# A change to a kernel

A Trainium2 kernel in raw Bass. Each change is traced through the code before it is run; then its result is given, and at the end why.

## The inputs

From the reference program:

~~~python
D_MODEL = 1024
BATCH = 1
SEQ = 256
DEPTH = 1
N_HEADS = 8
HEAD_DIM = 64
ATTN_WIDTH = N_HEADS * HEAD_DIM
ATTN_SCALE = HEAD_DIM ** -0.5
IDX_HEADS = 8
IDX_DIM = 64
IDX_SCALE = (IDX_HEADS ** -0.5) * (IDX_DIM ** -0.5)
TOPK_MAX = 256
Q_BLOCK = 128
CONV_CH = 512
CONV_WIDTH = 31
N_BRANCH = 2
N_BUCKETS = 32
MAX_DISTANCE = 128
N_EXPERTS = 32
TOP_K_EXPERTS = 4
D_EXPERT = 1024
SWIGLU_LIMIT = 7.0
SWIGLU_ALPHA = 1.702
PLE_DIM = 256
LN_EPS = 1e-5
DEEPNORM_ALPHA = (2 * DEPTH) ** 0.25
DEEPNORM_BETA = (8 * DEPTH) ** -0.25
IN_SPLITS = [ATTN_WIDTH, ATTN_WIDTH, ATTN_WIDTH, IDX_HEADS * IDX_DIM, IDX_DIM, IDX_HEADS,
             2 * CONV_CH, D_MODEL, D_MODEL]
IN_COLS = sum(IN_SPLITS)
kernel_name = "hybrid_dsa_conformer_moe_block"
_drawn_inputs = setup_inputs
def setup_inputs(seed: int = 0) -> dict:
    key = jax.random.key(seed)
    ks = jax.random.split(key, 26)
    f32 = jnp.float32
    def nrm(k, shape, fan_in, scale=1.0):
        return jax.random.normal(k, shape, f32) * (scale * fan_in ** -0.5)
    def small(k, shape, s=0.02):
        return jax.random.normal(k, shape, f32) * s
    L = DEPTH
    return {
        "x": jax.random.normal(ks[0], (BATCH, SEQ, D_MODEL), f32),
        "p": jax.random.normal(ks[1], (DEPTH, BATCH, SEQ, PLE_DIM), f32),
        "w_in": nrm(ks[2], (L, D_MODEL, IN_COLS), D_MODEL),
        "b_in": small(ks[3], (L, IN_COLS)),
        "w_o_attn": nrm(ks[4], (L, ATTN_WIDTH, D_MODEL), ATTN_WIDTH),
        "w_dw": nrm(ks[5], (L, CONV_WIDTH, CONV_CH), CONV_WIDTH),
        "b_dw": small(ks[6], (L, CONV_CH)),
        "conv_ln_g": 1.0 + small(ks[7], (L, CONV_CH)),
        "conv_ln_b": small(ks[8], (L, CONV_CH)),
        "w_o_conv": nrm(ks[9], (L, CONV_CH, D_MODEL), CONV_CH),
        "w_out": nrm(ks[10], (L, D_MODEL, D_MODEL), D_MODEL, DEEPNORM_BETA),
        "ln1_g": 1.0 + small(ks[11], (L, D_MODEL)),
        "ln1_b": small(ks[12], (L, D_MODEL)),
        "w_router": nrm(ks[13], (L, D_MODEL, N_EXPERTS), D_MODEL),
        "b_router": small(ks[14], (L, N_EXPERTS), 0.01),
        "w_gate_up": nrm(ks[15], (L, N_EXPERTS, D_MODEL, 2 * D_EXPERT), D_MODEL),
        "b_gate_up": small(ks[16], (L, N_EXPERTS, 2 * D_EXPERT)),
        "w_down": nrm(ks[17], (L, N_EXPERTS, D_EXPERT, D_MODEL), D_EXPERT, DEEPNORM_BETA),
        "b_down": small(ks[18], (L, N_EXPERTS, D_MODEL)),
        "w_ple_gate": nrm(ks[19], (L, D_MODEL, D_MODEL), D_MODEL),
        "w_ple_proj": nrm(ks[20], (L, PLE_DIM, D_MODEL), PLE_DIM, DEEPNORM_BETA),
        "ln2_g": 1.0 + small(ks[21], (L, D_MODEL)),
        "ln2_b": small(ks[22], (L, D_MODEL)),
        "rel_bias": small(ks[23], (N_BUCKETS, N_HEADS), 0.5),
    }
def setup_inputs(seed=0):
    import zlib
    import numpy as np
    out = dict(_drawn_inputs(seed))
    spreads = {}
    factors = {'b_dw': 3.281,
     'conv_ln_g': 4.217,
     'conv_ln_b': 4.547,
     'b_router': 3.382,
     'b_gate_up': 8.0,
     'b_down': 6.627,
     'ln2_g': 2.748,
     'ln2_b': 2.828}
    for name, (base, spread) in spreads.items():
        noise = np.random.default_rng([zlib.crc32(name.encode()), seed]).standard_normal(out[name].shape)
        drawn = base * np.exp(spread * noise) if base else spread * noise
        out[name] = __import__('jax').numpy.asarray(drawn.astype(out[name].dtype))
    for name, factor in factors.items():
        out[name] = (out[name] * factor).astype(out[name].dtype)
    return out
~~~

## The kernel

This version passes the check below. Parts that the changes do not touch are left out, as marked.

~~~python
import concourse.bass as bass
from concourse import mybir
from contextlib import ExitStack
import math
import numpy as np
D, S, P = 1024, 256, 128
NT = S // P
KD = D // P
H, HD = 8, 64
TOPK = min(256, S // 4)
IDX_SCALE = (8 ** -0.5) * (64 ** -0.5)
CW, CC = 31, 512
NB = 32
# ... lines 14 to 27 stand in the diff
NS = 12
ES = 16
# ... lines 30 to 39 left out
UNROLL = 4
assert UNROLL * CPE % ES == 0
TILES = ["qi"] * 4 + ["q"] * 4 + ["k"] * 4 + ["a", "a", "g", "g"] * 2 + ["ga"] * 8 + ["gc"] * 8
def rel_bucket_onehot():
    dist = (S - 1) - np.arange(S + P)
    d = np.maximum(dist, 1).astype(np.float32)
    large = 16 + (np.log(d / np.float32(16)) / np.float32(math.log(128 / 16)) * np.float32(16)).astype(np.int32)
    bucket = np.where(dist < 16, dist, np.minimum(large, NB - 1))
# ... lines 48 to 54 stand in the diff
    def up(self, k=1):
        self.n += k
        return self.n
def program(nc, x, xT, pT, w_in, bT, bki, b_in, w_oa, w_oc, w_out, dwT, convT, ln1g, ln1b, w_r, b_r,
            w_gu, bguT, w_dn, b_dn, w_pg, w_pp, ln2g, ln2b, relb, onehot, passes, out, table):
    F32, I32, U32 = mybir.dt.float32, mybir.dt.int32, mybir.dt.uint32
    ALU, ACT, AX = mybir.AluOpType, mybir.ActivationFunctionType, mybir.AxisListType
    ctx = ExitStack()
    with ctx:
        def sb(name, shape, dt=F32):
            return ctx.enter_context(nc.sbuf_tensor(name, shape, dt))
        def sem(name):
            return ctx.enter_context(nc.semaphore(name))
        ring = sb("ring", [P, NS, SLOT])
        arena = sb("arena", [P, 27400])
        bank = [ctx.enter_context(nc.psum_tensor(f"bank{i}", [P, 512], F32)) for i in range(8)]
        def view(at, n):
            return arena[:, at:at + n]
        x1 = view(0, 2048).rearrange("p (t d) -> p t d", t=NT)
# ... lines 74 to 92 left out
        amask = view(23672, 384)
        relu = view(24056, 768).rearrange("p (b s) -> p b s", b=2)
# ... lines 95 to 103 stand in the diff
        mean = view(9216, 256)
        std = view(22904, 256)
# ... lines 106 to 110 left out
        sg = view(o + 4096, 512).rearrange("p (f c) -> p f c", f=8)
        act_sb = view(o + 4608, 512).rearrange("p (f c) -> p f c", f=8)
# ... lines 113 to 124 stand in the diff
        bki_sb = view(o + 136, 1)
        dw = view(o + 137, 124).rearrange("p (a j) -> p a j", a=4)
# ... lines 127 to 132 left out
        mv = view(o + 353, 4).rearrange("p (t h) -> p t h", t=NT)
# ... lines 134 to 137 left out
        NEP = NE + 2
        mask = view(o + 392, NT * NEP).rearrange("p (t e) -> p t e", t=NT)
        gate = view(o + 460, NT * NEP).rearrange("p (t e) -> p t e", t=NT)
        slot1 = view(o + 528, NT * NEP).rearrange("p (t e) -> p t e", t=NT)
# ... lines 142 to 144 left out
        selg = view(o + 1204, 512).rearrange("p (q t h c) -> p q t h c", q=2, t=NT, h=2)
        need = view(o + 1716, 1)[0:MORE, :]
# ... lines 147 to 159 stand in the diff
        e_in = [sem(f"expert_slot{i}_in") for i in range(ES)]
        arrived = [sem(f"slot{i}_arrived") for i in range(NS)]
        chunk_used = sem("chunk_used")
# ... lines 163 to 165 left out
        tab_out, hankel_in, ln_in = sem("tab_out"), sem("hankel_in"), sem("ln_in")
# ... lines 167 to 189 left out
        xt_done, x1T_out = sem("x1T_done"), sem("x1T_out")
        rl_done, rl_shift, rl_exp = sem("rl_done"), sem("rl_shift"), sem("rl_exp")
# ... lines 192 to 197 stand in the diff
        first_zero, first_rows = sem("first_zero"), sem("first_rows")
        sgt_done, g2_out, gu_done, h_out = sem("sgt_done"), sem("g2_out"), sem("gu_done"), sem("h_out")
        comb_done, t_done, t_read = sem("comb_done"), sem("t_done"), sem("t_read")
        sw_biased, sw_summed, sw_prod = sem("sw_biased"), sem("sw_summed"), sem("sw_prod")
        sig_in, sig_out, act_ready = sem("sig_in"), sem("sig_out"), sem("act_ready")
# ... lines 203 to 248 left out
        with nc.Block() as block:
# ... lines 250 to 264 left out
            def _(g):
# ... lines 266 to 270 left out
                g.memset(ones, 1.0).then_inc(consts, 1)
                g.memset(epsc, EPS).then_inc(consts, 1)
# ... lines 273 to 279 stand in the diff
                g.wait_ge(pool_chain, 3)
                g.affine_select(out=ident, in_=ident, compare_op=ALU.not_equal, fill=1.0, base=0,
                                pattern=[[-1, P]], channel_multiplier=1).then_inc(consts, 1)
                g.affine_select(out=flip, in_=flip, compare_op=ALU.not_equal, fill=1.0, base=-(P - 1),
                                pattern=[[1, P]], channel_multiplier=1).then_inc(consts, 1)
                g.affine_select(out=upper, in_=upper, compare_op=ALU.is_gt, fill=0.0, base=0,
                                pattern=[[1, P]], channel_multiplier=-1).then_inc(consts, 1)
# ... lines 287 to 292 left out
                g.affine_select(out=score[:, 0:P], in_=score[:, 0:P], compare_op=ALU.is_ge, fill=BELOW,
                                base=0, pattern=[[-1, P]], channel_multiplier=1).then_inc(score_masked, 1)
                g.affine_select(out=score[:, P:3 * P], in_=score[:, P:3 * P], compare_op=ALU.is_ge, fill=BELOW,
                                base=P, pattern=[[-1, S]], channel_multiplier=1).then_inc(score_masked, 1)
                g.wait_ge(chosen, 1)
                g.affine_select(out=amask[:, 0:P], in_=amask[:, 0:P], compare_op=ALU.is_ge, fill=NEG,
                                base=0, pattern=[[-1, P]], channel_multiplier=1).then_inc(amask_ready, 1)
                g.affine_select(out=amask[:, P:3 * P], in_=amask[:, P:3 * P], compare_op=ALU.is_ge, fill=NEG,
                                base=P, pattern=[[-1, S]], channel_multiplier=1).then_inc(amask_ready, 1)
            @block.tensor
            def _(pe):
# ... lines 304 to 441 left out
                for t in range(NT):
                    pe.wait_ge(x1_ready, t + 1)
                    for k in range(KD):
                        mm = pe.transpose(bank[2 * t + k // 4][:, (k % 4) * P:(k % 4 + 1) * P],
                                          x1[:, t, k * P:(k + 1) * P], ident)
# ... lines 447 to 452 left out
                    mm.then_inc(rl_done, 1)
                pe.wait_ge(mask_ready, 2)
# ... lines 455 to 461 stand in the diff
                mm.then_inc(cum_done, 1)
                pe.wait_ge(more_ready, 1)
                pe.matmul(bank[4][0:MORE, 0:1], upper[0:MORE, 0:MORE], need, start=True, stop=True).then_inc(rank_done, 1)
                pe.wait_ge(more_ready, 2)
                pe.matmul(bank[5][0:1, 0:LIST], expert_no, place, start=True, stop=True)
                pe.matmul(bank[5][0:1, LIST:LIST + 1], need, ones[0:MORE, 0:1], start=True, stop=True
                          ).then_inc(list_done, 1)
            @block.scalar
            def _(a):
# ... lines 471 to 474 left out
                a.dma_start(bwi, b_in[WI0:WI0 + 8].partition_broadcast(P)).then_inc(small_in, 16)
                a.dma_start(pass_c, passes).then_inc(small_in, 16)
                a.dma_start(vb, b_in[V0:V0 + 512].partition_broadcast(P)).then_inc(late_in, 16)
# ... lines 478 to 480 left out
                a.dma_start(br, b_r.partition_broadcast(P)).then_inc(late_in, 16)
# ... lines 482 to 484 left out
                a.activation(tab_sb[:, :], bank[7][0:H, 0:S + P], ACT.Identity).then_inc(tab_ready, 1)
                a.wait_ge(small_in, 16 * 4)
                cnt = Tally()
                def evac(dst, func, bias, scale=1.0):
                    n = cnt.n
                    a.wait_ge(tile_done, n + 1)
                    a.activation(dst, bank[n % 4][:, 0:S], func, bias=bias, scale=scale).then_inc(tile_out, 1)
# ... lines 492 to 495 left out
                a.activation(kiT, bank[6][:, 0:S], ACT.Identity, bias=bki_sb).then_inc(wi_out, 1)
# ... lines 497 to 529 left out
                for h in range(H):
# ... lines 531 to 536 left out
                    a.activation(pT_h[:, h % 2, :], bank[4 + h % 2][:, 0:3 * P], ACT.Identity).then_inc(pt_out, 1)
                    if h % 2 == 1:
                        a.wait_ge(pv_done, h + 1)
                        a.activation(attnT[:, h // 2, :], bank[6 + (h // 2) % 2][:, 0:S], ACT.Identity
# ... lines 541 to 547 stand in the diff
                    a.wait_ge(pple_done, j + 1)
                    a.activation(pple[:, j // 2, (j % 2) * 512:(j % 2) * 512 + 512], bank[6 + j % 2][:, :], ACT.Identity
                                 ).then_inc(pple_out, 1)
                a.wait_ge(conv_ready, 1)
                a.dma_start(lnb1, ln1b.partition_broadcast(P)).then_inc(ln_in, 16)
                for t in range(NT):
                    a.wait_ge(var1, t + 1)
                    a.activation(rstd[:, t:t + 1], mv[:, t, 1:2], ACT.Sqrt, bias=epsc).then_inc(std1, 1)
# ... lines 556 to 567 left out
            def _(v):
                c = Tally()
                v.wait_ge(small_in, 16 * 4)
                nc.vector.tensor_scalar(bq, bT_sb[:, 4:8], 0.125, None, ALU.mult).then_inc(bq_ready, 1)
                v.wait_ge(wi_done, 2)
                nc.vector.tensor_tensor(wsc, bank[7][:, 0:16].rearrange("p (t h) -> p t h", t=NT),
                                        bwi.unsqueeze(1).to_broadcast([P, NT, 8]), ALU.add).then_inc(v_chain, 1)
                v.wait_ge(v_chain, c.up())
                nc.vector.tensor_scalar(wsc, wsc, IDX_SCALE, None, ALU.mult).then_inc(wi_out, 1)
# ... lines 577 to 601 left out
                nc.vector.tensor_scalar(amask, rest, -3.2e38, NEG, ALU.is_gt, ALU.mult).then_inc(chosen, 1)
                v.wait_ge(late_in, 16 * 6)
                for n in range(4):
                    j, t = n // 2, n % 2
                    v.wait_ge(v_done, n + 1)
                    nc.vector.tensor_tensor(v_sb[:, t, j * 256:(j + 1) * 256], bank[4 + 2 * j + t][:, 0:256],
                                            vb[:, j * 256:(j + 1) * 256], ALU.add).then_inc(v_out, 1)
# ... lines 609 to 614 left out
                for t, (lo, n) in enumerate(((0, P), (P, S))):
                    nc.vector.tensor_reduce(mx[:, t, :], logit[:, :, lo:lo + n], AX.X, ALU.max).then_inc(v_chain, 1)
                    v.wait_ge(v_chain, c.up())
                    nc.vector.tensor_scalar(mx[:, t, :], mx[:, t, :], -1.0, None, ALU.mult).then_inc(max_ready, 1)
                v.wait_ge(consts, 11)
                for a in range(2):
                    v.wait_ge(tile_out, 16 + 4 * a)
                    nc.vector.tensor_tensor(u_sb[:, 2 * a:2 * a + 2, CW - 1:U], cy[:, 2 * a:2 * a + 2, :],
                                            cg[:, 2 * a:2 * a + 2, :], ALU.mult).then_inc(v_chain, 1)
                v.wait_ge(v_chain, c.up(2))
                for a in range(4):
                    nc.vector.tensor_scalar(cy[:, a, :], u_sb[:, a, 0:S], dw[:, a, 0:1], cv[:, 0, a:a + 1],
                                            ALU.mult, ALU.add).then_inc(v_chain, 1)
                c.up(4)
                base = c.n
                with v.Fori(1, CW) as j:
                    for a in range(4):
                        v.wait_ge(v_chain, base - 7 + a + j * 4)
                        nc.vector.scalar_tensor_tensor(cy[:, a, :], u_sb[:, a, bass.ds(j, S)], dw[:, a, bass.ds(j, 1)],
                                                       cy[:, a, :], ALU.mult, ALU.add).then_inc(v_chain, 1)
                v.wait_ge(v_chain, c.up(4 * (CW - 1)))
                nc.vector.sem_inc(conv_y, 1)
# ... lines 637 to 644 left out
                nc.vector.tensor_scalar(mean, bank[7][:, 0:S], 1.0 / CC, None, ALU.mult).then_inc(v_chain, 1)
                v.wait_ge(v_chain, c.up())
                nc.vector.tensor_tensor(cy[:, :, :], cy[:, :, :], mean.unsqueeze(1).to_broadcast([P, 4, S]),
                                        ALU.subtract).then_inc(centred, 1)
                def merge(n):
                    v.wait_ge(y_done, n + 1)
                    b = bank[n % 4][:, 0:S]
                    if n < 8:
                        nc.vector.tensor_tensor(merged[:, n, :], b, sga[:, n, :], ALU.mult).then_inc(y_out, 1)
                    else:
                        m = n - 8
                        nc.vector.tensor_tensor(sgc[:, m, :], b, sgc[:, m, :], ALU.mult).then_inc(y_out, 1)
# ... lines 657 to 662 left out
                nc.vector.tensor_tensor(cy[:, :, :], cy[:, :, :], std.unsqueeze(1).to_broadcast([P, 4, S]),
                                        ALU.mult).then_inc(v_chain, 1)
                v.wait_ge(v_chain, c.up())
                for a in range(4):
                    nc.vector.tensor_scalar(cy[:, a, :], cy[:, a, :], cv[:, 1, a:a + 1], cv[:, 2, a:a + 1],
                                            ALU.mult, ALU.add).then_inc(norm_ready, 1)
                for n in range(8):
                    merge(n)
                    if n == 3:
                        v.wait_ge(csig_ready, 1)
                        v.wait_ge(norm_ready, 4)
                        nc.vector.tensor_tensor(cy[:, :, :], cy[:, :, :], cg[:, :, :], ALU.mult).then_inc(conv_ready, 1)
# ... lines 675 to 677 left out
                for t in range(NT):
                    v.wait_ge(mix_done, 1 + 4 * t)
                    for j in range(2):
                        nc.vector.scalar_tensor_tensor(res[:, t, j * 512:(j + 1) * 512], x_sb[:, t, j * 512:(j + 1) * 512],
                                                       ALPHA, bank[4 + 2 * t + j][:, :], ALU.mult, ALU.add
                                                       ).then_inc(v_chain, 1)
                        v.wait_ge(v_chain, c.up())
                        nc.vector.bn_stats(stats[:, t, j, :], res[:, t, j * 512:(j + 1) * 512]).then_inc(v_chain, 1)
                        c.up()
                    v.wait_ge(v_chain, c.n)
                    nc.vector.bn_aggr(mv[:, t, :], stats[:, t, :, :]).then_inc(var1, 1)
                    v.wait_ge(std1, t + 1)
# ... lines 690 to 696 stand in the diff
                                                   ALU.mult, ALU.add).then_inc(x1_ready, 1)
                for t in range(NT):
                    v.wait_ge(rl_done, t + 1)
                    nc.vector.tensor_tensor(rl[:, t, :], bank[4 + t][:, 0:NE], br, ALU.add).then_inc(v_chain, 1)
# ... lines 701 to 717 left out
                nc.vector.tensor_tensor(gate[:, :, 0:NE], rl[:, :, :], mask[:, :, 0:NE], ALU.mult).then_inc(v_chain, 1)
                v.wait_ge(v_chain, c.up())
                nc.vector.tensor_reduce(rstd[:, 0:2], gate[:, :, 0:NE], AX.X, ALU.add).then_inc(v_chain, 1)
# ... lines 721 to 723 left out
                nc.vector.tensor_tensor(gate[:, :, 0:NE], gate[:, :, 0:NE],
                                        rstd[:, 0:2].unsqueeze(2).to_broadcast([P, NT, NE]), ALU.mult
                                        ).then_inc(v_chain, 1)
                c.up()
                v.wait_ge(cum_done, 1)
                for t in range(NT):
# ... lines 730 to 735 stand in the diff
                nc.vector.tensor_scalar(place, iota_e[0:MORE, 0:LIST], bank[4][0:MORE, 0:1], need, ALU.is_equal, ALU.mult
                                        ).then_inc(more_ready, 1)
                v.wait_ge(list_done, 1)
                nc.vector.tensor_copy(more[:, :], bank[5][0:1, 0:LIST + 1])
        def gather(pe):
            for k in range(KD):
                for t in range(NT):
                    mm = pe.matmul(bank[4 + k // 4][:, (k % 4) * P:(k % 4 + 1) * P], x1[:, t, k * P:(k + 1) * P],
                                   sel[:, t, :, :], start=(t == 0), stop=(t == NT - 1))
            return mm
        def gate_up(pe, w, k, q, done=None):
            a = (k % 2) * CAP
            for n in BANK_ORDER:
                mm = pe.matmul(bank[n][a:a + CAP, :], XT[:, k, q, :], w[:, n * 512:(n + 1) * 512],
# ... lines 750 to 755 stand in the diff
                for f in range(4):
                    at = g * 1024 + (4 * hh + f) * P
                    mm = pe.transpose(bank[4 + 2 * hh + g][:, f * P:(f + 1) * P], hsb[:, at:at + P], ident)
            return mm
        def down(pe, w, f, kk):
            a = (f % 2) * CAP
            for n in range(2):
                mm = pe.matmul(bank[6 + n][a:a + CAP, :], act_sb[:, f, :], w[:, kk * 1024 + n * 512:kk * 1024 + (n + 1) * 512],
                               start=(f < 2), stop=(f >= 6))
            return mm
# ... lines 766 to 772 left out
        def swiglu(v, e, hh, n):
            fs = slice(4 * hh, 4 * hh + 4)
            for g, dst in enumerate((gt, up)):
                v.wait_ge(t_done, n)
                src_ = halves(4 + 2 * hh + g)
                nc.vector.tensor_tensor(dst[:, fs, :], src_[:, :, 0, :],
                                        bgu_of(e, g, hh).to_broadcast([P, 4, CAP]), ALU.add).then_inc(sw_biased, 1)
                v.wait_ge(sw_biased, n * 2 - 1 + g)
                nc.vector.tensor_tensor(dst[:, fs, :], src_[:, :, 1, :], dst[:, fs, :], ALU.add
                                        ).then_inc(sw_summed, 1)
            v.wait_ge(sw_summed, n * 2 - 1)
            nc.vector.tensor_scalar(gt[:, fs, :], gt[:, fs, :], LIMIT, None, ALU.min).then_inc(sig_in, 1)
            v.wait_ge(sw_summed, n * 2)
            nc.vector.tensor_scalar(up[:, fs, :], up[:, fs, :], LIMIT, -LIMIT, ALU.min, ALU.max).then_inc(t_read, 1)
            v.wait_ge(t_read, n)
            v.wait_ge(sig_in, n)
            nc.vector.scalar_tensor_tensor(up[:, fs, :], up[:, fs, :], 1.0, gt[:, fs, :], ALU.add, ALU.mult
                                           ).then_inc(sw_prod, 1)
# ... lines 791 to 802 stand in the diff
            for q in range(2):
                for t in range(NT):
                    nc.vector.tensor_tensor(
                        selg[:, q, t, :, :], sel[:, t, q:q + 1, :].to_broadcast([P, 2, CAP]),
                        gate[:, t, bass.ds(first + q, 1)].unsqueeze(2).to_broadcast([P, 2, CAP]),
                        ALU.mult).then_inc(selg_ready if (q, t) == (1, 1) else selg_part, 1)
        with nc.Block() as block:
            @block.sync
            def _(sp):
# ... lines 812 to 828 left out
                with sp.If(n_more > 0):
                    with sp.Fori(0, n_more) as r:
                        e = sp.value_load(more[0:1, bass.ds(r, 1)], min_val=0, max_val=NE - 1)
                        for c in range(CPE):
                            sp.wait_ge(*expert_used(r + (NE - 1), c))
                            load_expert(sp, e, UNROLL - 1, c)
            @block.gpsimd
            def _(g):
# ... lines 837 to 839 left out
                g.dma_start(ysb[0:NE, :], b_dn).then_inc(first_rows, 16)
                g.wait_ge(first_rows, 16)
# ... lines 842 to 874 stand in the diff
                pe.wait_ge(selg_ready, 1)
                gather(pe).then_inc(gath_done, 1)
                for t in range(NT):
                    mm = pe.transpose(bank[6][0:NE, t * P:(t + 1) * P], gate[:, t, 0:NE], ident)
                mm.then_inc(gT_done, 1)
                with pe.Fori(0, NE // UNROLL) as i:
                    for q in range(UNROLL):
                        e = i * UNROLL + q
                        pair = i * (UNROLL // 2) + q // 2
                        if q % 2 == 0:
                            pe.wait_ge(xt_ready, pair + 1)
                            pe.wait_ge(selg_ready, pair + 1)
# ... lines 887 to 899 stand in the diff
                        e = r + NE
                        def chunk(c):
                            i = (UNROLL - 1) * CPE + c
                            pe.wait_ge(e_in[i % ES], r * 16 + (16 * NE * CPE // ES + 16))
                            return expert_w(UNROLL - 1, c)
# ... lines 905 to 911 left out
                        gather(pe).then_inc(gath_done, 1)
                        pe.wait_ge(xt_ready, r + (NE // 2 + 2))
                        for t in range(NT):
                            mm = pe.transpose(bank[4][:, t * P:(t + 1) * P],
                                              selg[:, 0, t, :, :].rearrange("p h c -> p (h c)"), ident)
                        mm.then_inc(sgt_done, 1)
                        pe.wait_ge(acc_out, e * 4 + 8)
                        for k in range(KD):
                            mm = gate_up(pe, chunk(k), k, 0, gu_done)
                            if k < KD - 1:
                                mm.then_inc(chunk_used, 1)
                        pe.wait_ge(g2_out, e + 2)
# ... lines 924 to 930 stand in the diff
                with pe.Else():
                    pe.wait_ge(y_sb_out, NE + 1)
                    pe.wait_ge(acc_out, 4 * NE + 4)
                for j in range(4):
# ... lines 935 to 942 stand in the diff
                        a.activation(XT[:, 4 * b:4 * b + 4, :, :],
                                     bank[4 + b][:, :].rearrange("p (k q c) -> p k q c", k=4, q=2),
                                     ACT.Identity).then_inc(xt_half if b == 0 else xt_ready, 1)
# ... lines 946 to 955 stand in the diff
                                     scale=SW_ALPHA).then_inc(sig_out, 1)
                def rows_out(e):
                    a.wait_ge(d_done, e + 1)
                    for n in range(2):
                        a.activation(ysb[:, n * 512:(n + 1) * 512], bank[6 + n][:, :], ACT.Identity
# ... lines 961 to 963 left out
                a.wait_ge(first_zero, 2)
                a.activation(G2[0:NE, 1, :], bank[6][0:NE, 0:S], ACT.Identity).then_inc(g2_out, 1)
# ... lines 966 to 973 stand in the diff
                n_more = a.value_load(more[0:1, LIST:LIST + 1], min_val=0, max_val=LIST)
                with a.If(n_more > 0):
# ... lines 976 to 982 stand in the diff
                def add_rows(n):
                    for j in range(4):
                        v.wait_ge(comb_done, n + (j + 1))
                        v.wait_ge(acc_out, n + (j + 1))
                        nc.vector.tensor_tensor(acc_part(j), bank[j][:, :], acc_part(j), ALU.add).then_inc(acc_out, 1)
                select(v, 0, 1)
                for j in range(4):
                    nc.vector.tensor_scalar(acc_part(j), x1[:, j // 2, (j % 2) * 512:(j % 2) * 512 + 512], ALPHA,
                                            None, ALU.mult).then_inc(acc_out, 1)
# ... lines 992 to 1011 stand in the diff
                            swiglu(v, e, hh, r * 2 + (2 * NE + hh + 1))
                with v.If(n_more > 0):
                    add_rows(n_more * 4 + 4 * NE)
                with v.Else():
                    add_rows(4 * NE)
        with nc.Block() as block:
            @block.tensor
            def _(pe):
# ... lines 1020 to 1025 left out
                for t in range(NT):
                    pe.wait_ge(hT_out, 2 * t + 2)
                    for j in range(4):
# ... lines 1029 to 1033 left out
                                           hT[:, k, t * P:(t + 1) * P], w[:, k, :], start=(k == 0), stop=(k == KD - 1))
                        if j % 2 == 1:
# ... lines 1036 to 1041 stand in the diff
                                 bank[n][:, :].rearrange("p (k t) -> p k t", k=4), ACT.Identity).then_inc(hT_out, 1)
                for n in range(4):
                    a.wait_ge(pg_done, n + 1)
                    a.activation(pge[:, n // 2, (n % 2) * 512:(n % 2) * 512 + 512], bank[4 + n][:, :], ACT.Sigmoid
                                 ).then_inc(pge_ready, 1)
                for t in range(NT):
                    a.wait_ge(var2, t + 1)
                    a.activation(rstd[:, t:t + 1], mv[:, t, 1:2], ACT.Sqrt, bias=epsc).then_inc(std2, 1)
            @block.vector
            def _(v):
                c = Tally()
                for t in range(NT):
                    for j in range(2):
                        at = slice(j * 512, (j + 1) * 512)
                        v.wait_ge(pge_ready, 2 * t + j + 1)
                        nc.vector.tensor_tensor(pge[:, t, at], pge[:, t, at], pple[:, t, at], ALU.mult).then_inc(t_chain, 1)
                        v.wait_ge(t_chain, c.up())
                        nc.vector.tensor_tensor(pge[:, t, at], pge[:, t, at], acc[:, t, at], ALU.add).then_inc(t_chain, 1)
                        v.wait_ge(t_chain, c.up())
                        nc.vector.bn_stats(stats[:, t, j, :], pge[:, t, at]).then_inc(t_chain, 1)
                        v.wait_ge(t_chain, c.up())
                    nc.vector.bn_aggr(mv[:, t, :], stats[:, t, :, :]).then_inc(var2, 1)
                    v.wait_ge(std2, t + 1)
# ... lines 1065 to 1071 stand in the diff
                                                   ALU.mult, ALU.add).then_inc(out_ready, 1)
            @block.sync
            def _(sp):
                for t in range(NT):
                    sp.wait_ge(out_ready, t + 1)
                    sp.dma_start(out[t * P:(t + 1) * P, :], pge[:, t, :]).then_inc(out_done, 16)
                sp.wait_ge(out_done, 32)
_INS = ["x", "xT", "pT", "w_in", "bT", "bki", "b_in", "w_oa", "w_oc", "w_out", "dwT", "convT", "ln1g", "ln1b", "w_r",
# ... lines 1080 to 1114 left out
~~~

## The check

Each version is built for the chip and then run in the instruction-level simulator with its race detector on. The run must end, and the outputs must be finite and agree with the reference within bounds. A version can fail by a data race, a semaphore race, a deadlock, NaN or inf, wrong values, a read of memory that it has not written, or a refusal by the build. The simulator fills memory that was never written with NaN and refuses most reads of bytes that still belong to an earlier tile.

## Change 1, to the kernel above

~~~diff
--- before.py
+++ after.py
@@ -14,14 +14,15 @@
 NE, TOPE = 32, 4
 PD = 256
 CAP = 64
+WIDE = 2 * CAP
 LIMIT, SW_ALPHA = 7.0, 1.702
 EPS = 1e-5
 ALPHA = 2 ** 0.25
 NEG = -1.0e30
 BELOW = -3.0e38
 TAKEN = -3.4e38
-NPASS = S // CAP
-MORE = (NPASS - 1) * NE
+NMORE = (S - WIDE) // CAP
+MORE = NMORE * NE
 LIST = NT * P * TOPE // CAP
 Q0, K0, V0, QI0 = 0, 512, 1024, 1536
 KI0, WI0, CA0, CG0, GA0, GC0, IN_COLS = 2048, 2112, 2120, 2632, 3144, 4168, 5192
@@ -48,7 +49,7 @@
     return ((bucket[None, :] == np.arange(NB)[:, None]) & (dist >= 0)[None, :]).astype(np.float32)
 BANK_ORDER = (0, 2, 1, 3)
 def further_passes():
-    return np.stack([np.repeat(np.arange(1, NPASS) * CAP, NE), np.tile(np.arange(NE), NPASS - 1)], axis=1).astype(np.float32)
+    return np.stack([np.repeat(WIDE + CAP * np.arange(NMORE), NE), np.tile(np.arange(NE), NMORE)], axis=1).astype(np.float32)
 class Tally:
     def __init__(self, start=0):
         self.n = start
@@ -95,9 +96,8 @@
         pT_h = view(24056, 768).rearrange("p (b s) -> p b s", b=2)
         attnT = view(8192, 1024).rearrange("p (a t) -> p a t", a=4)
         merged = acc.rearrange("p t d -> p (t d)").rearrange("p (a t) -> p a t", a=KD)
-        lng = view(19832, 1024)
+        lng1 = view(19832, 1024)
         lnb1 = view(12664, 1024)
-        lnb2 = view(22904, 1024)
         extra = [view(at, SLOT) for at in (13688, 15736, 17784, 20856)]
         res = view(6144, 2048).rearrange("p (t d) -> p t d", t=NT)
         x1T = view(8192, 2048).rearrange("p (k t) -> p k t", k=KD)
@@ -113,12 +113,16 @@
         ysb = view(o + 5120, 1024)
         G2 = view(o + 6144, 512).rearrange("p (q t) -> p q t", q=2)
         sel = view(o + 6656, 256).rearrange("p (t q c) -> p t q c", t=NT, q=2)
+        XT_w = view(19832, 1024).rearrange("p (k c) -> p k c", k=KD)
+        act_w = view(22904, 1024).rearrange("p (f c) -> p f c", f=8)
+        gt_w, up_w, sg_w = (view(o + at, 512).rearrange("p (f c) -> p f c", f=4) for at in (3072, 3584, 4096))
+        sel_w = view(o + 6656, 256).rearrange("p (t c) -> p t c", t=NT)
         hT = view(13688, 2048).rearrange("p (k t) -> p k t", k=KD)
         pge = view(15736, 2048).rearrange("p (t d) -> p t d", t=NT)
+        lng2, lnb2 = view(7168, 1024), view(8192, 1024)
         o = 24824
         ident, flip, upper, ones = (view(o + P * j, P) for j in range(4))
         o += 512
-        iota_c = view(o, CAP)
         iota_e = view(o + 64, NE)
         bT_sb = view(o + 96, 36)
         bq = view(o + 132, 4)
@@ -147,13 +151,16 @@
         pass_c = view(o + 1717, 2)[0:MORE, :]
         above, expert_no = pass_c[:, 0:1], pass_c[:, 1:2]
         place = view(o + 1719, LIST)[0:MORE, :]
-        assert o + 1735 <= 27400
+        iota_c = view(o + 1735, WIDE)
+        wide_f = view(o + 1863, NE)[0:1, :]
+        assert o + 1895 <= 27400
         relb_sb = sb("relb_sb", [NB, H])
         oneh_sb = sb("oneh_sb", [NB, S + P])
         tab_sb = sb("tab_sb", [H, S + P])
         wr_sb = sb("wr_sb", [P, KD, NE])
         idxu = sb("idxu", [P, NT, 8], U32)
         more = sb("more", [1, LIST + 1], I32)
+        wide = sb("wide", [1, NE], I32)
         pT_sb = view(10496, 512).rearrange("p (k t) -> p k t", k=2)
         wpp_sb = view(6144, 2048).rearrange("p (k d) -> p k d", k=2)
         vb = view(13688, 512)
@@ -192,6 +199,9 @@
         mask_ready, cum_done, more_ready = sem("mask_ready"), sem("cum_done"), sem("more_ready")
         rank_done, list_done = sem("rank_done"), sem("list_done")
         slot_moved = sem("slot_moved")
+        wide_ready = sem("wide_ready")
+        selw_ready, gathw_done, xtw_ready = sem("selw_ready"), sem("gathw_done"), sem("xtw_ready")
+        selw_onehot = sem("selw_onehot")
         selg_ready, selg_part, sel_ready = sem("selg_ready"), sem("selg_part"), sem("sel_ready")
         gath_done, xt_half, xt_ready = sem("gath_done"), sem("xt_half"), sem("xt_ready")
         gT_done, acc_out = sem("gT_done"), sem("acc_out")
@@ -273,7 +283,7 @@
                 g.memset(mask[:, :, :], 0.0).then_inc(consts, 1)
                 g.memset(gate[:, :, :], 0.0).then_inc(consts, 1)
                 g.memset(slot1[:, :, :], 0.0).then_inc(consts, 1)
-                g.iota(iota_c, [[1, CAP]], base=1, channel_multiplier=0,
+                g.iota(iota_c, [[1, WIDE]], base=1, channel_multiplier=0,
                        allow_small_or_imprecise_dtypes=True).then_inc(consts, 1)
                 g.iota(iota_e, [[1, NE]], base=0, channel_multiplier=0,
                        allow_small_or_imprecise_dtypes=True).then_inc(consts, 1)
@@ -455,7 +465,9 @@
                 pe.matmul(bank[6][:, 0:NE], upper, mask[:, 0, 0:NE], start=True, stop=True)
                 pe.matmul(bank[6][:, NE:2 * NE], upper, mask[:, 1, 0:NE], start=True, stop=False)
                 pe.matmul(bank[6][:, NE:2 * NE], ones, mask[:, 0, 0:NE], start=False, stop=True)
-                for j in range(NPASS - 1):
+                for t in range(NT):
+                    pe.matmul(bank[6][0:1, 2 * NE:3 * NE], ones[:, 0:1], mask[:, t, 0:NE], start=(t == 0), stop=(t == NT - 1))
+                for j in range(NMORE):
                     for t in range(NT):
                         mm = pe.matmul(bank[7][j * NE:(j + 1) * NE, 0:1], mask[:, t, 0:NE], ones[:, 0:1],
                                        start=(t == 0), stop=(t == NT - 1))
@@ -541,7 +553,7 @@
                                      ).then_inc(attn_out, 1)
                 a.wait_ge(var_done, 1)
                 a.activation(std, bank[5][:, 0:S], ACT.Sqrt, bias=epsc, scale=1.0 / CC).then_inc(std_ready, 1)
-                a.dma_start(lng, ln1g.partition_broadcast(P)).then_inc(ln_in, 16)
+                a.dma_start(lng1, ln1g.partition_broadcast(P)).then_inc(ln_in, 16)
                 a.wait_ge(norm_ready, 4)
                 a.activation(cg, cy, ACT.Sigmoid).then_inc(csig_ready, 1)
                 for j in range(4):
@@ -690,7 +702,7 @@
                     v.wait_ge(ln_in, 32)
                     nc.vector.reciprocal(rstd[:, t:t + 1], rstd[:, t:t + 1]).then_inc(v_chain, 1)
                     v.wait_ge(v_chain, c.up())
-                    nc.vector.scalar_tensor_tensor(res[:, t, :], res[:, t, :], mv[:, t, 0:1], lng,
+                    nc.vector.scalar_tensor_tensor(res[:, t, :], res[:, t, :], mv[:, t, 0:1], lng1,
                                                    ALU.subtract, ALU.mult).then_inc(v_chain, 1)
                     v.wait_ge(v_chain, c.up())
                     nc.vector.scalar_tensor_tensor(x1[:, t, :], res[:, t, :], rstd[:, t:t + 1], lnb1,
@@ -730,6 +742,10 @@
                     nc.vector.scalar_tensor_tensor(slot1[:, t, 0:NE], bank[6][:, t * NE:(t + 1) * NE], 1.0,
                                                    mask[:, t, 0:NE], ALU.add, ALU.mult).then_inc(v_chain, 1)
                     c.up()
+                nc.vector.tensor_scalar(wide_f, bank[6][0:1, 2 * NE:3 * NE], float(CAP), None, ALU.is_gt
+                                        ).then_inc(wide_ready, 1)
+                v.wait_ge(wide_ready, 1)
+                nc.vector.tensor_copy(wide[:, :], wide_f).then_inc(wide_ready, 1)
                 nc.vector.tensor_tensor(need, bank[7][0:MORE, 0:1], above, ALU.is_gt).then_inc(more_ready, 1)
                 v.wait_ge(more_ready, 1)
                 v.wait_ge(rank_done, 1)
@@ -750,6 +766,24 @@
                                start=(k < 2), stop=(k >= KD - 2))
                 if k == KD - 1:
                     mm.then_inc(done, 1)
+            return mm
+        def gather_wide(pe):
+            for k in range(KD):
+                for t in range(NT):
+                    mm = pe.matmul(bank[4 + k // 4][:, (k % 4) * P:(k % 4 + 1) * P], x1[:, t, k * P:(k + 1) * P],
+                                   sel_w[:, t, :], start=(t == 0), stop=(t == NT - 1))
+            return mm
+        def gate_up_wide(pe, w, k, done):
+            for n in BANK_ORDER:
+                mm = pe.matmul(bank[n][:, :], XT_w[:, k, :], w[:, n * 512:(n + 1) * 512],
+                               start=(k == 0), stop=(k == KD - 1))
+                if k == KD - 1:
+                    mm.then_inc(done, 1)
+            return mm
+        def down_wide(pe, w, f, kk):
+            for n in range(2):
+                mm = pe.matmul(bank[6 + n][:, :], act_w[:, f, :], w[:, kk * 1024 + n * 512:kk * 1024 + (n + 1) * 512],
+                               start=(f == 0), stop=(f == 7))
             return mm
         def turn(pe, hh):
             for g in range(2):
@@ -791,12 +825,38 @@
             v.wait_ge(sw_prod, n)
             v.wait_ge(sig_out, n)
             nc.vector.tensor_tensor(act_sb[:, fs, :], up[:, fs, :], sg[:, fs, :], ALU.mult).then_inc(act_ready, 1)
+        def swiglu_wide(v, e, hh, n):
+            for g, dst in enumerate((gt_w, up_w)):
+                v.wait_ge(t_done, n)
+                nc.vector.tensor_tensor(dst, bank[4 + 2 * hh + g][:, :].rearrange("p (f c) -> p f c", f=4),
+                                        bgu_of(e, g, hh).to_broadcast([P, 4, WIDE]), ALU.add).then_inc(sw_biased, 1)
+            v.wait_ge(sw_biased, n * 2)
+            nc.vector.sem_inc(sw_summed, 2)
+            nc.vector.tensor_scalar(gt_w, gt_w, LIMIT, None, ALU.min).then_inc(sig_in, 1)
+            nc.vector.tensor_scalar(up_w, up_w, LIMIT, -LIMIT, ALU.min, ALU.max).then_inc(t_read, 1)
+            v.wait_ge(t_read, n)
+            v.wait_ge(sig_in, n)
+            nc.vector.scalar_tensor_tensor(up_w, up_w, 1.0, gt_w, ALU.add, ALU.mult).then_inc(sw_prod, 1)
+            v.wait_ge(sw_prod, n)
+            v.wait_ge(sig_out, n)
+            nc.vector.tensor_tensor(act_w[:, 4 * hh:4 * hh + 4, :], up_w, sg_w, ALU.mult).then_inc(act_ready, 1)
         def bgu_of(e, g, hh):
             at = g * 8 + 4 * hh
             return bgu[:, bass.ds(e, 1), at:at + 4].rearrange("p e f -> p (e f)").unsqueeze(2)
+        def select_wide(v, e, q):
+            nc.vector.tensor_tensor(sel_w, iota_c.unsqueeze(1).to_broadcast([P, NT, WIDE]),
+                                    slot1[:, :, bass.ds(e, 1)].to_broadcast([P, NT, WIDE]),
+                                    ALU.is_equal).then_inc(selw_onehot, 1)
+            nc.vector.tensor_scalar(slot1[:, :, bass.ds(e, 1)], slot1[:, :, bass.ds(e, 1)], float(CAP),
+                                    None, ALU.subtract).then_inc(slot_moved, 1)
+            v.wait_ge(selw_onehot, e + 1)
+            for t in range(NT):
+                nc.vector.tensor_scalar(selg[:, q, t, :, :].rearrange("p h c -> p (h c)"), sel_w[:, t, :],
+                                        gate[:, t, bass.ds(e, 1)], None, ALU.mult
+                                        ).then_inc(selw_ready if t == NT - 1 else selg_part, 1)
         def select(v, first, n0):
             nc.vector.tensor_tensor(sel[:, :, :, :],
-                                    iota_c.unsqueeze(1).unsqueeze(1).to_broadcast([P, NT, 2, CAP]),
+                                    iota_c[:, 0:CAP].unsqueeze(1).unsqueeze(1).to_broadcast([P, NT, 2, CAP]),
                                     slot1[:, :, bass.ds(first, 2)].unsqueeze(3).to_broadcast([P, NT, 2, CAP]),
                                     ALU.is_equal).then_inc(sel_ready, 1)
             v.wait_ge(sel_ready, n0)
@@ -842,33 +902,44 @@
                 g.sem_inc(y_sb_out, 1)
             @block.tensor
             def _(pe):
-                def first_half(e, q, sel_n, chunk):
+                def first_half(e, q, chunk, wide_e):
+                    with pe.If(wide_e > 0):
+                        pe.wait_ge(selw_ready, e + 1)
+                        gather_wide(pe).then_inc(gathw_done, 1)
+                        pe.wait_ge(xtw_ready, e + 1)
+                    with pe.Else():
+                        pe.sem_inc(gathw_done, 1)
                     for t in range(NT):
                         mm = pe.transpose(bank[4][:, t * P:(t + 1) * P],
                                           selg[:, q % 2, t, :, :].rearrange("p h c -> p (h c)"), ident)
                     mm.then_inc(sgt_done, 1)
                     pe.wait_ge(acc_out, e * 4 + 4)
-                    for k in range(KD):
-                        w = chunk(k)
-                        mm = gate_up(pe, w, k, q % 2, gu_done)
-                        if k < KD - 1:
-                            mm.then_inc(chunk_used, 1)
+                    with pe.If(wide_e > 0):
+                        for k in range(KD):
+                            mm = gate_up_wide(pe, chunk(k), k, gu_done)
+                            if k < KD - 1:
+                                mm.then_inc(chunk_used, 1)
+                    with pe.Else():
+                        for k in range(KD):
+                            mm = gate_up(pe, chunk(k), k, q % 2, gu_done)
+                            if k < KD - 1:
+                                mm.then_inc(chunk_used, 1)
                     pe.wait_ge(g2_out, e + 2)
                     for hh in range(2):
                         pe.wait_ge(h_out, e * 4 + (2 + 2 * hh))
                         turn(pe, hh).then_inc(t_done, 1)
-                def rows_in(e, q, n0):
+                def rows_in(e, q):
                     pe.wait_ge(y_sb_out, e + 1)
                     for j in range(4):
                         combine(pe, 1 - q % 2, j).then_inc(comb_done, 1)
-                def second_half(e, q, chunk):
+                def second_half(e, chunk, product=down):
                     pe.wait_ge(t_read, e * 2 + 2)
                     for f in range(8):
                         if f % 4 == 0:
                             pe.wait_ge(act_ready, e * 2 + (f // 4 + 1))
                         if f % 2 == 0:
                             w = chunk(KD + f // 2)
-                        mm = down(pe, w, f, f % 2)
+                        mm = product(pe, w, f, f % 2)
                         if f % 2 == 1 and f < 7:
                             mm.then_inc(chunk_used, 1)
                     mm.then_inc(d_done, 1)
@@ -887,13 +958,17 @@
                         def chunk(c):
                             pe.wait_ge(*expert_in(i, q, c))
                             return expert_w(q, c)
-                        first_half(e, q, pair, chunk)
-                        rows_in(e, q, 0)
+                        wide_e = pe.value_load(wide[0:1, bass.ds(e, 1)], min_val=0, max_val=1)
+                        first_half(e, q, chunk, wide_e)
+                        rows_in(e, q)
                         if q % 2 == 1:
                             pe.wait_ge(selg_ready, pair + 2)
                             pe.wait_ge(t_read, e * 2 + 1)
                             gather(pe).then_inc(gath_done, 1)
-                        second_half(e, q, chunk)
+                        with pe.If(wide_e > 0):
+                            second_half(e, chunk, down_wide)
+                        with pe.Else():
+                            second_half(e, chunk)
                 n_more = pe.value_load(more[0:1, LIST:LIST + 1], min_val=0, max_val=LIST)
                 with pe.If(n_more > 0):
                     with pe.Fori(0, n_more) as r:
@@ -924,7 +999,7 @@
                         for hh in range(2):
                             pe.wait_ge(h_out, e * 4 + (2 + 2 * hh))
                             turn(pe, hh).then_inc(t_done, 1)
-                        second_half(e, 1, chunk)
+                        second_half(e, chunk)
                 with pe.If(n_more > 0):
                     pe.wait_ge(y_sb_out, n_more + (NE + 1))
                     pe.wait_ge(acc_out, n_more * 4 + (4 * NE + 4))
@@ -935,8 +1010,6 @@
                     combine(pe, 1, j).then_inc(comb_done, 1)
             @block.scalar
             def _(a):
-                a.dma_start(lng, ln2g.partition_broadcast(P)).then_inc(ln_in, 16)
-                a.dma_start(lnb2, ln2b.partition_broadcast(P)).then_inc(ln_in, 16)
                 def xt_out(n):
                     a.wait_ge(gath_done, n)
                     for b in range(2):
@@ -946,10 +1019,15 @@
                 def gates_out(e, q):
                     a.wait_ge(sgt_done, e + 1)
                     a.activation(G2[:, q, :], bank[4][:, 0:S], ACT.Identity).then_inc(g2_out, 1)
-                def products_out(e):
+                def sums_out(e):
                     for n, b in enumerate(BANK_ORDER):
                         a.wait_ge(gu_done, e * 4 + (n + 1))
                         a.activation(hsb[:, b * 512:(b + 1) * 512], bank[b][:, :], ACT.Identity).then_inc(h_out, 1)
+                def sigmoids_wide(e):
+                    for hh in range(2):
+                        a.wait_ge(sig_in, e * 2 + (hh + 1))
+                        a.activation(sg_w, gt_w, ACT.Sigmoid, scale=SW_ALPHA).then_inc(sig_out, 1)
+                def sigmoids(e):
                     for hh in range(2):
                         a.wait_ge(sig_in, e * 2 + (hh + 1))
                         a.activation(sg[:, 4 * hh:4 * hh + 4, :], gt[:, 4 * hh:4 * hh + 4, :], ACT.Sigmoid,
@@ -966,8 +1044,20 @@
                 with a.Fori(0, NE // UNROLL) as i:
                     for q in range(UNROLL):
                         e = i * UNROLL + q
+                        wide_e = a.value_load(wide[0:1, bass.ds(e, 1)], min_val=0, max_val=1)
+                        with a.If(wide_e > 0):
+                            a.wait_ge(gathw_done, e + 1)
+                            for b in range(2):
+                                a.activation(XT_w[:, 4 * b:4 * b + 4, :], bank[4 + b][:, :].rearrange("p (k c) -> p k c", k=4),
+                                             ACT.Identity).then_inc(xt_half if b == 0 else xtw_ready, 1)
+                        with a.Else():
+                            a.sem_inc(xtw_ready, 1)
                         gates_out(e, q % 2)
-                        products_out(e)
+                        sums_out(e)
+                        with a.If(wide_e > 0):
+                            sigmoids_wide(e)
+                        with a.Else():
+                            sigmoids(e)
                         if q % 2 == 1:
                             xt_out(i * (UNROLL // 2) + (q // 2 + 2))
                         rows_out(e)
@@ -976,7 +1066,8 @@
                     with a.Fori(0, n_more) as r:
                         xt_out(r + (NE // 2 + 2))
                         gates_out(r + NE, 1)
-                        products_out(r + NE)
+                        sums_out(r + NE)
+                        sigmoids(r + NE)
                         rows_out(r + NE)
             @block.vector
             def _(v):
@@ -992,20 +1083,33 @@
                 with v.Fori(0, NE // UNROLL) as i:
                     for q in range(UNROLL):
                         e = i * UNROLL + q
+                        wide_e = v.value_load(wide[0:1, bass.ds(e, 1)], min_val=0, max_val=1)
+                        with v.If(wide_e > 0):
+                            v.wait_ge(gath_done, i * (UNROLL // 2) + (q // 2 + 1))
+                            select_wide(v, e, q % 2)
+                        with v.Else():
+                            nc.vector.sem_inc(selw_onehot, 1)
+                            nc.vector.sem_inc(slot_moved, 1)
+                            nc.vector.sem_inc(selw_ready, 1)
                         if q % 2 == 1:
                             v.wait_ge(sgt_done, e + 1)
                             select(v, e + 1, i * (UNROLL // 2) + (q // 2 + 2))
-                        for hh in range(2):
-                            swiglu(v, e, hh, e * 2 + (hh + 1))
+                        with v.If(wide_e > 0):
+                            for hh in range(2):
+                                swiglu_wide(v, e, hh, e * 2 + (hh + 1))
+                        with v.Else():
+                            for hh in range(2):
+                                swiglu(v, e, hh, e * 2 + (hh + 1))
                         add_rows(e * 4)
                 n_more = v.value_load(more[0:1, LIST:LIST + 1], min_val=0, max_val=LIST)
                 with v.If(n_more > 0):
                     with v.Fori(0, n_more) as r:
                         e = v.value_load(more[0:1, bass.ds(r, 1)], min_val=0, max_val=NE - 1)
                         v.wait_ge(gath_done, r + (NE // 2 + 1))
+                        v.wait_ge(slot_moved, r + NE)
                         nc.vector.tensor_scalar(slot1[:, :, bass.ds(e, 1)], slot1[:, :, bass.ds(e, 1)], float(CAP),
                                                 None, ALU.subtract).then_inc(slot_moved, 1)
-                        v.wait_ge(slot_moved, r + 1)
+                        v.wait_ge(slot_moved, r + (NE + 1))
                         select(v, e, r + (NE // 2 + 2))
                         add_rows(r * 4 + 4 * NE)
                         for hh in range(2):
@@ -1036,6 +1140,8 @@
                             mm.then_inc(pg_done, 1)
             @block.scalar
             def _(a):
+                a.dma_start(lng2, ln2g.partition_broadcast(P)).then_inc(ln_in, 16)
+                a.dma_start(lnb2, ln2b.partition_broadcast(P)).then_inc(ln_in, 16)
                 for n in range(4):
                     a.wait_ge(hT_done, n + 1)
                     a.activation(hT[:, 4 * (n % 2):4 * (n % 2) + 4, (n // 2) * P:(n // 2 + 1) * P],
@@ -1065,7 +1171,7 @@
                     nc.vector.reciprocal(rstd[:, t:t + 1], rstd[:, t:t + 1]).then_inc(t_chain, 1)
                     v.wait_ge(t_chain, c.up())
                     v.wait_ge(ln_in, 64)
-                    nc.vector.scalar_tensor_tensor(pge[:, t, :], pge[:, t, :], mv[:, t, 0:1], lng,
+                    nc.vector.scalar_tensor_tensor(pge[:, t, :], pge[:, t, :], mv[:, t, 0:1], lng2,
                                                    ALU.subtract, ALU.mult).then_inc(t_chain, 1)
                     v.wait_ge(t_chain, c.up())
                     nc.vector.scalar_tensor_tensor(pge[:, t, :], pge[:, t, :], rstd[:, t:t + 1], lnb2,
~~~

### Trace

1. Hunks in order.
 - Constants: WIDE=128, NMORE=(256-128)/64=2, MORE=64 (was 96).
 - `further_passes`: bases 128 and 192, shape [64, 2].
 - Views: `lng` becomes `lng1`; ln2 views move to 7168 and 8192. New views `XT_w` at 19832, `act_w` at 22904, `gt_w`/`up_w`/`sg_w` at o+3072/3584/4096, `sel_w` at o+6656. `iota_c` moves to o+1735, and `wide_f` sits at o+1863.
 - New tensor `wide`; five new semaphores.
 - Router: counts into bank 6 row 0, columns 64:96; `wide_f` and `wide` are written.
 - Expert helpers: wide gather, gate_up, down, swiglu and select.
 - Expert loop: PE, ACT and DVE each load `wide_e` and branch.
 - Further passes: `slot_moved` offset by NE.
 - ln2 loads move into the tail block.

2. Space. After `o = 24824; o += 512`, o is 25336. `o + 1895` = 27231, under 27400. `place` is o+1719 to o+1735, since LIST = 2·128·4/64 = 16, so `iota_c` at o+1735 is adjacent and 128 wide to o+1863. No overlap. `idxu` and `wide` are separate; `wide` is 128 bytes. Old `iota_c` at o..o+64 is vacated.

3. Constants over partitions. `need`, `place` and `pass_c` use [0:MORE] = 64 partitions. The loop over j writes `bank[7][j * NE:(j + 1) * NE, 0:1]` for j=0,1: starts 0 and 32, legal. `upper[0:MORE, 0:MORE]` is 64 square. `iota_e[0:MORE, 0:LIST]` fits. `expert_no` [64,1] against `place` [64,16] matches. The list holds at most: 1024 assignments; an expert with count >128 gives one pass, >192 two, so few; 16 is ample.

4. New count matmul: output bank 6 partition 0, columns 64:96, `ones[:, 0:1]` as stationary gives M=1. The first has start=True. The Trainium skill on PSUM says such a start clears the written bits of the whole bank for the quadrant, not the data. Earlier groups in bank 6 are finished: the group on 32:64 ended with `ones`, so only bits are lost. t=1 accumulates on columns set by t=0. Sound. `mm.then_inc(cum_done, 1)` is on the last matmul of bank 7, later in PE order; the skill says matmuls complete in program order. DVE waits `cum_done` 1 before reading.

5. `wide_f` on DVE: input bank 6 row 0, compare is_gt 64.0, output fp32 SBUF row [1,32]. `wide_ready` 1 is awaited, then the copy to I32. Both legal. Counts are exact integers. `wide` is read by `value_load` in the next `nc.Block()`. `more` is written last in the same block and read similarly in the next, and the copy of `wide` has an increment only; nothing waits wide_ready 2. Is this ordered? The block boundary is what orders `more`, whose final copy has no increment shown at all, so the boundary must drain or barrier; the wide copy precedes `more`'s copy on the same DVE queue. It closes on the Block end, the same mechanism that covers `slot1`, whose gather uses it.

6. Does `slot1` remain right? slot1 = (rank+1)·mask, so 1..n for members and 0 for others. `iota_c` is 1..128. `select_wide` compares against 1..128, then subtracts CAP=64 from `slot1[:, :, e]`. Why 64? A further pass subtracts another 64 then selects 1..64: after the wide pass minus 64, first further pass total 128, selecting 129..192. With above=128 that matches. Second: 192. Right. For a narrow expert no further pass exists, since count ≤64. Non-members go negative and match nothing.

7. Hazard inside `select_wide`: the subtraction writes slot1 column e while `sel_w` is being made from slot1. No wait stands between them. Is a write after a read on the same DVE queue safe? The skill says the next DVE operation does not start until the pipe empties, and warns only about read after write. Within the code, `tensor_scalar` clamps up then `scalar_tensor_tensor` waits for it. The column read precedes. Closed by in-order reading on one queue.

8. `select` for q odd reads slot1 columns e+1 and e+2 with `bass.ds(first, 2)`, where first=e+1. The wide subtraction at e touches column e only: disjoint. The pad NE+2 covers e=31: columns 32,33. But race checking: `select(v, 0, 1)` read columns 0,1 earlier, before the subtraction of column 0, on the same queue. Fine. In the further loop, `v.wait_ge(slot_moved, r + NE)` covers the wide subtractions: each e gives exactly one increment, either by the subtraction or by `nc.vector.sem_inc(slot_moved, 1)`. Is the increment ordering an issue? `sem_inc` is possibly a sequencer instruction, which could fire before an earlier engine instruction finishes. For e wide then e+1 narrow, slot_moved could reach its count early in pieces: the value NE needs all 32, including the engine ones, so NE is reached only when all land. Sound for the total.

9. The same question for `selw_onehot`: `v.wait_ge(selw_onehot, e + 1)` with earlier increments from sem_inc for narrow experts and engine writes for wide, each awaited. Wide e waits its own, so all earlier ones are awaited. The count at e is e plus its own. Sound. `selw_ready`: PE waits e+1 only in wide; each expert gives one. A narrow expert's sem_inc follows a wide one's engine increment: PE awaited the latter only if wide, which holds. DVE could run ahead? Value ≥ e+1 needs e+1 increments; increments for later experts come only after `swiglu` of e, which needs PE's progress. Not ahead.

10. `sel_w` aliases `sel` (o+6656, 256). `sel` for the pair is read by the `gather` matmuls; `v.wait_ge(gath_done, i*2 + q//2 + 1)` gates the overwrite: pair 0 needs 1. That is the pair's gather. Then at odd q, `select(v, e+1, …)` overwrites `sel` again after `v.wait_ge(sgt_done, e + 1)`; gather_wide at e precedes the transposes on PE in order, and PE matmuls complete in order, so sgt_done e+1 covers it. For even wide e followed by odd wide e+1: sel_w rewrite at e+1 needs gather_wide(e) done; DVE awaited t_done for e's swiglu, later on PE. Good.

11. `selg`: select fills both q for the pair. The wide form overwrites `selg[:, q]` with [t, 128] = h,c flattened. Previous reader of selg[:, q]: transposes at e-2, long awaited through t_done. WAW with select's own selg writes: DVE in order. PE readers: narrow branch waits `selg_ready` pair+1; wide waits selw_ready. For odd q, `select` rewrites selg after sgt_done e+1, the last reader. `selw_ready` is on t=1, with t=0 on selg_part earlier; in-order completion on the strict FIFO. RAW through `sel_w`: awaited. In DVE `sel_ready` counts are unaffected.

12. `selg_part` is never seen awaited; an increase in its count is harmless by the printed lines.

13. Gather banks. gather_wide writes banks 4 and 5. At even q, who last read them? Narrow gather of the pair was evacuated by `xt_out`; PE waits `xt_ready pair+1` and `selg_ready pair+1` at q even before. ACT's XT copies of banks 4, 5 finished by xt_ready: xt_half b=0 precedes, ACT FIFO. At odd q, banks 4 and 5 last held the previous expert's G2 transpose (ACT read, awaited g2_out) and `turn` outputs hh=0 (read by DVE, awaited t_read e*2+2 in second_half). For even e then odd e+1: second_half(e) waits `t_read` 2e+2, so both hh reads of all banks 4..7... t_read increments on the up clamp, after both biases. In swiglu_wide, t_read follows `sw_biased n*2` wait, so bank reads are done. Good. combine writes banks 0..3; down writes 6, 7.

14. First trip e=0 wide: banks 4/5 free; bank 6 gT transposes are not touched. After gather_wide, `xtw_ready e+1` is awaited, then bank 4 is overwritten with transposes: ACT has copied. xtw_ready is the b=1 copy. In the narrow case `a.sem_inc(xtw_ready, 1)` on ACT, `pe.sem_inc(gathw_done, 1)` on PE. PE's wait on xtw_ready e+1 in wide: increments e from earlier plus this one. Can gathw_done from PE run ahead? PE waits for xtw_ready in wide, so no.

 But a narrow `pe.sem_inc(gathw_done)` after a wide engine increment: ordered by PE's xtw_ready wait. So the different increments on `gathw_done` from PE are all ordered here. ACT's wide wait at e+1: PE could be at e+1's sem_inc only after e. Fine; but could ACT at wide e see a count met by later increments? PE blocks. Good.

15. `XT_w` at 19832..20856. Formerly lng there. `extra` slots are at 13688, 15736, 17784, 20856 with SLOT presumably 2048: 17784+2048=19832 and 20856+2048=22904, so 19832 and 22904 are exactly the gaps formerly used by lng (1024) and lnb2 (1024). act_w 22904..23928: `std` 22904, `amask` 23672 end 24056, from phase one, dead. Up to 24824 the rest is relu. lng ln1 DMA into 19832 was read in phase one. Clean.

16. `gt_w` etc.: `o` here is an earlier base; sg at o+4096, act_sb o+4608, ysb o+5120. gt and up presumably at o+3072 and o+3584 (line left out): 512 each, f=8 c=64. gt_w is [4,128] = 512. Shared between hh: swiglu_wide hh=1 writes gt_w while ACT reads gt_w for hh=0's sigmoid? DVE at hh=0 waits `sig_out n` before the final product, so the sigmoid read is done. sg_w: ACT at hh=1 writes after sig_in 2e+2, which DVE posts after issuing the hh=0 product reading sg_w. The sig_in increment is on the min instruction, later in the DVE FIFO than the product. The DVE pipeline order: the skill says an operation waits for the earlier pipe to empty; the product also precedes instructions held by `wait_ge(sw_biased, n*2)`. The wait on sw_biased `n * 2` at hh=1 does prove the product's completion, by engine FIFO completion: its increments come from instructions later than the product. The narrow `sg` has separate halves within an expert but is rewritten across experts: sg hh=0 at e+1 after sig_in 2e+3, with product hh=1 only preceding; product hh=0 earlier. There act_ready→PE→… orders it. For the wide hh=1: `up_w` hh=1 write likewise follows its reader on the same queue.

 In-order completion holds for DVE by FIFO, so sig_in n=2 implies product n=1 complete.

17. swiglu_wide: clamps. `v.wait_ge(sw_biased, n * 2)` then clamp in place. sw_biased total: each hh posts 2 in both forms; narrow waits n*2-1+g: matched. `nc.vector.sem_inc(sw_summed, 2)`: narrow later waits sw_summed n*2-1 and n*2. After wide n, count is 2n; matched. Could sem_inc fire early? It follows the wait on the sequencer; earlier narrow adds on sw_summed at n-1 were awaited at 2(n-1). Sound. sig_in, t_read, sw_prod, sig_out, act_ready: one each. Good. The order differs: narrow waits sw_summed n*2 before `up`; wide waited both.

18. The bgu broadcast: `bgu_of` yields [P,4,1] broadcast to 128. PSUM is one input: bank [P,512] as 4x128. turn writes bank 4+2hh+g columns f*128, transposing hsb[:, 128 columns]. In wide, hsb rows are 128 tokens, columns g*1024+(4hh+f)*128: matches. In narrow, partitions split into two K halves. Good; `hsb` is from banks 0..3 with [P,512].

19. gate_up_wide: XT_w[:,k,:] [128,128], start k==0, full banks. gu_done posted per bank in BANK_ORDER at k=7, four per expert: narrow the same. `mm.then_inc(chunk_used)` for k<7 on the last matmul; for k=7 the mm already has gu_done, so the chunk_used of chunk 7 is handled in the usual way. second_half's `f % 2 == 1 and f < 7` is common, so counts match. Bank 0..3 free: `acc_out e*4+4` wait.

20. down_wide: act_w[:, f, :] K=128, M=128; start f==0, stop 7; banks 6, 7. Narrow writes partition halves with f parity. ysb rows 128 and combine uses G2 with contraction 128: selg's [h, c] flattened transposed gives [128 rows, tokens]; wide slots 1..128. G2 matches. t_read 2e+2 gates banks 6/7 before. Good.

21. The gather at odd q writes banks 4, 5 after `t_read e*2+1`: hh=0 clamped. In wide that still covers bank 4, 5 reads. XT narrow copy by `xt_out` on ACT: placed after sigmoids, matches. XT overwritten while narrow odd expert's gate_up reads? gath_done follows on PE. Wide reads XT_w only. XT_w overwritten at e+1 after gathw_done, after PE's gate_up_wide(e).

 Deadlock at odd wide: DVE order: select_wide, wait sgt_done e+1, select, swiglu. PE: selw_ready → gather_wide → xtw_ready → transpose → sgt_done. ACT: previous rows_out(e-1) then XT_w copy, gates_out. PE `rows_in` waits y_sb_out e+1. ACT rows_out(e-1) needs d_done e, PE's second_half(e-1), earlier. DVE add_rows(e-1) needs comb_done from rows_in(e-1), earlier. No cycle. At even wide: DVE waits gath_done pair+1, posted in the previous odd trip, or for pair 0 by the gather before the loop. Good. `select_wide` at even e versus PE waiting selg_ready pair+1: already posted.

22. acc_out e*4+4: PE's gate_up at e waits add_rows(e-1)'s four; at e=0 the four initial scalings. DVE select_wide(e) after add_rows(e-1). Fine.

23. ln2: lng2 7168..8192, lnb2 8192..9216, loaded in the tail block. These lie in the old `res`/x1T region (6144..10240), and `pple`, `acc`, `stats` positions are left out. The tail's `x1`-derived transposes use hT at 13688. acc is read in the tail; the address of `acc` and `pple` is unseen. wpp_sb at 6144..8192 and merged aliases acc; res 6144..8192 with wpp earlier. bank-wise `attnT` 8192 coexists with merged. If o for expert views is near 6144, lng2 would alias hsb (before o+3072, gt), dead by the tail. DVE waits `ln_in 64`; earlier 32 from ln1, plus 32. Formerly the same total.

24. Control flow on engines: `value_load` on PE, ACT, DVE inside Fori with register e; nested If inside Fori. `wide_e` is held over two Ifs on ACT and DVE and three on PE. n_more is loaded with the same method. PE's `wide_e` loaded per unroll, four per loop; register capacity is not covered by the Trainium skill.

25. Added iota of 128 on iota_c and narrow `select` uses [0:CAP]: covered. gT rows use gate unchanged. The further loop's gate_up uses q=0, with `halves` narrow forms; e = r+32 there in PE; unchanged.

26. Weighing. The riskiest new access is `sel_w` over `sel`, closed by `v.wait_ge(gath_done, i * (UNROLL // 2) + (q // 2 + 1))` and, for reuse, by `v.wait_ge(sgt_done, e + 1)`. Next is the sg_w reuse, resting on DVE FIFO completion. Residual doubt lies in unseen addresses and the unawaited `wide_ready` 2. The forecast is a pass.

Verdict before the run: it passes the check (chance of passing: 73 in 100).

### Result

The version failed with a data race.

~~~text
RaceCondition: Single-core race (core 0)
WRITE(arena) without proper synchronization with prior op READ(arena) which is DVE instruction #600, but this WRITE is only synchronized with DVE instructions through #594.
Prior Instruction I-4222 : DVE TensorTensor wait:S[gath_done]>=R[DVE_tmp_4011] out=[dt.float32@arena_set+12800:[[27400, 128], [1, 256]]] in=[dt.float32@arena_set+27071:[[27400, 128], [0, 2], [1, 128]], dt.float32@arena_set:R[DVE_tmp_4007][[27400, 128], [34, 2], [0, 128]]] op=AluOpType.is_equal  update:S[selw_onehot]++1
Current Instruction I-4223 : DVE TensorScalarPtr out=[dt.float32@arena_set:R[DVE_tmp_4007][[27400, 128], [34, 2]]] in=[dt.float32@arena_set:R[DVE_tmp_4007][[27400, 128], [34, 2]], 64] op0=AluOpType.subtract reverse0=False op1=AluOpType.bypass reverse1=False apply_transpose=False is_tensor_scalar_addr=False is_scalar_tensor_tensor=False is_tensor_tensor_scan=False negate_second_output=False  update:S[slot_moved]++1
~~~

## Trying a fix

Step 7 raised and dismissed it: I-4223 subtracts in `slot1` with DVE known complete only through #594, while I-4222 (#600) reads it. `selw_onehot` must be awaited first. The same slip: `swiglu_wide` at hh=1 rewrites `up_w` without awaiting hh=0's product, which reads it; `act_ready` supplies that.

~~~diff
--- before.py
+++ after.py
@@ -841,4 +841,5 @@
             v.wait_ge(sig_out, n)
             nc.vector.tensor_tensor(act_w[:, 4 * hh:4 * hh + 4, :], up_w, sg_w, ALU.mult).then_inc(act_ready, 1)
+            v.wait_ge(act_ready, n)
         def bgu_of(e, g, hh):
             at = g * 8 + 4 * hh
@@ -848,7 +849,7 @@
                                     slot1[:, :, bass.ds(e, 1)].to_broadcast([P, NT, WIDE]),
                                     ALU.is_equal).then_inc(selw_onehot, 1)
+            v.wait_ge(selw_onehot, e + 1)
             nc.vector.tensor_scalar(slot1[:, :, bass.ds(e, 1)], slot1[:, :, bass.ds(e, 1)], float(CAP),
                                     None, ALU.subtract).then_inc(slot_moved, 1)
-            v.wait_ge(selw_onehot, e + 1)
             for t in range(NT):
                 nc.vector.tensor_scalar(selg[:, q, t, :, :].rearrange("p h c -> p (h c)"), sel_w[:, t, :],
~~~

The moved wait reaches e + 1 through the one-hot instruction itself, so the subtraction follows its read. Each half posts one `act_ready` in either form, so the count n is exact and the added wait holds hh=1 until the product has read `up_w`. Neither wait needs another engine beyond those already awaited, so no deadlock arises. The doubt left is another hidden same-engine overlap or a fault in left-out lines. Chance of passing: 82 in 100.

The patched version passed the check.

The run confirms the first repair: the reported race is gone and no other shows. The `up_w` wait was not tested alone, so it is not proven necessary, and the patched version was not run on a chip. By the printed lines both gaps are closed, and the change is kept whole. At hh=1 the added wait orders a little more than needed: it holds `add_rows` until the product is complete. No further place to mend shows.

## Why change 1 failed

The checker gives queue order alone no credit for such a pair: a DVE write needs a wait or an explicit drain that covers the earlier DVE read of its bytes. Before the change, `sel_ready` and `gath_done` protected `slot1`, and separate halves protected `up`. Whether a chip is harmed is unclear: the Trainium skill describes a flush after each VectorE op, yet says a next op that is not held starts earlier; its measured stale cases are reads after writes.

The trace in hindsight. Step 7 closed the pair with "Closed by in-order reading on one queue." It assumed that the flush orders a write after a read and skipped the same page's warning that an op which is not held starts earlier. The printed lines showed the gap: the only wait on `selw_onehot` stood below the subtraction.

Step 16 repeated the error for `up_w`. "likewise follows its reader on the same queue" was put in place of a wait for the hh=0 product; `v.wait_ge(sw_biased, n * 2)` stands below the hh=1 bias that overwrites it. The patched version adds a wait at the end of `swiglu_wide`.

Step 8 reached a sound end for column 0 with "on the same queue"; what orders it is `v.wait_ge(sel_ready, n0)` inside `select`. Step 11 did so too with "DVE in order" for the two writes of `selg`: what orders them is the wait on `gath_done` before `select_wide`, since the gather on PE first waits for `selg_ready`. Step 26 then ranked `sel_w` and `sg_w` as the risks and left out `slot1`. The space sums hold: 25336 + 1735 = 27071, the offset in the message.

To carry over. When a change adds an in-place update or reuses one scratch buffer on DVE, find a wait that covers the earlier DVE instruction reading those bytes and that stands before the write. A wait after it, or queue order, does not satisfy this checker.
